# A change to a kernel

A Trainium2 kernel in Tile. Each change is traced through the code before it is run; then its result is given, and at the end why.

## The inputs

From the reference program:

~~~python
D_MODEL = 1024
BATCH = 1
SEQ = 512
DEPTH = 2
N_A_LAYERS = DEPTH // 2
N_B_LAYERS = DEPTH - N_A_LAYERS
SSM_GROUP = 16
SSM_GROUPS = D_MODEL // SSM_GROUP
SSM_STATE = 64
DT_MIN = 1e-3
DT_MAX = 1e-1
HEAD_DIM = 64
N_HEADS = D_MODEL // HEAD_DIM
DILATED_BRANCHES = ((128, 1), (512, 4), (2048, 16))
N_BRANCHES = len(DILATED_BRANCHES)
BRANCH_WIDTH = N_HEADS * HEAD_DIM
Q_WIDTH = N_BRANCHES * BRANCH_WIDTH
D_FF = 4 * D_MODEL
BLOCK = 128
EPS = 1e-6
NEG = -1e30
kernel_name = "yoco_s5_dilated_attn_hybrid"
_drawn_inputs = setup_inputs
def setup_inputs(seed: int = 0) -> dict:
    key = jax.random.key(seed)
    ks = jax.random.split(key, 24)
    f32 = jnp.float32
    def nrm(k, shape, std):
        return jax.random.normal(k, shape, f32) * std
    n_idx = jnp.arange(SSM_STATE, dtype=f32)
    gp = (N_A_LAYERS, SSM_GROUPS, SSM_STATE)
    return {
        "x": nrm(ks[0], (BATCH, SEQ, D_MODEL), 1.0),
        "c": nrm(ks[1], (BATCH, D_MODEL), 1.0),
        "ln_g": 1.0 + nrm(ks[2], (DEPTH, 2, D_MODEL), 0.02),
        "ada_w": nrm(ks[3], (DEPTH, 2, D_MODEL, 3 * D_MODEL), 0.5 * D_MODEL ** -0.5),
        "ada_b": nrm(ks[4], (DEPTH, 2, 3 * D_MODEL), 0.02),
        "ssm_lam_re": -0.5 + nrm(ks[5], gp, 0.01),
        "ssm_lam_im": math.pi * n_idx + nrm(ks[6], gp, 0.01),
        "ssm_log_dt": jax.random.uniform(ks[7], (N_A_LAYERS, SSM_GROUPS), f32, math.log(DT_MIN), math.log(DT_MAX)),
        "ssm_b_re": nrm(ks[8], gp + (SSM_GROUP,), (2 * SSM_GROUP) ** -0.5),
        "ssm_b_im": nrm(ks[9], gp + (SSM_GROUP,), (2 * SSM_GROUP) ** -0.5),
        "ssm_c_re": nrm(ks[10], (N_A_LAYERS, SSM_GROUPS, SSM_GROUP, SSM_STATE), 0.5),
        "ssm_c_im": nrm(ks[11], (N_A_LAYERS, SSM_GROUPS, SSM_GROUP, SSM_STATE), 0.5),
        "ssm_d": nrm(ks[12], (N_A_LAYERS, D_MODEL), 1.0),
        "ssm_w_glu": nrm(ks[13], (N_A_LAYERS, D_MODEL, 2 * D_MODEL), D_MODEL ** -0.5),
        "kv_g": 1.0 + nrm(ks[14], (D_MODEL,), 0.02),
        "kv_ada_w": nrm(ks[15], (D_MODEL, 2 * D_MODEL), 0.5 * D_MODEL ** -0.5),
        "kv_ada_b": nrm(ks[16], (2 * D_MODEL,), 0.02),
        "w_kv": nrm(ks[17], (D_MODEL, 2 * Q_WIDTH), D_MODEL ** -0.5),
        "attn_w_q": nrm(ks[18], (N_B_LAYERS, D_MODEL, Q_WIDTH), D_MODEL ** -0.5),
        "attn_w_o": nrm(ks[19], (N_B_LAYERS, BRANCH_WIDTH, D_MODEL), BRANCH_WIDTH ** -0.5),
        "mlp_w1": nrm(ks[20], (DEPTH, D_MODEL, D_FF), D_MODEL ** -0.5),
        "mlp_w2": nrm(ks[21], (DEPTH, D_FF, D_MODEL), D_FF ** -0.5),
        "final_g": 1.0 + nrm(ks[22], (D_MODEL,), 0.02),
    }
def setup_inputs(seed=0):
    import zlib
    import numpy as np
    out = dict(_drawn_inputs(seed))
    spreads = {}
    factors = {'ln_g': 4.254, 'ssm_lam_re': 8.0, 'kv_g': 8.0, 'kv_ada_b': 8.0, 'final_g': 2.835}
    for name, (base, spread) in spreads.items():
        noise = np.random.default_rng([zlib.crc32(name.encode()), seed]).standard_normal(out[name].shape)
        drawn = base * np.exp(spread * noise) if base else spread * noise
        out[name] = __import__('jax').numpy.asarray(drawn.astype(out[name].dtype))
    for name, factor in factors.items():
        out[name] = (out[name] * factor).astype(out[name].dtype)
    return out
~~~

## The kernel

This version passes the check below. Parts that the changes do not touch are left out, as marked.

~~~python
import math
from contextlib import ExitStack
import concourse.bass as bass
import concourse.tile as tile
from concourse import mybir
from concourse._compat import with_exitstack
F32 = mybir.dt.float32
F32R = mybir.dt.float32r
AF = mybir.ActivationFunctionType
ALU = mybir.AluOpType
P = 128
D = 1024
KT = D // P
T = 512
FF = 4 * D
L = 8
NC = T // L
GI = 32
EPS = 1e-6
MAGIC = 1.5 * 2.0 ** 23
TWO_PI_1 = 6.28125
TWO_PI_2 = 0.0019350051879882812
TWO_PI_3 = 2.0 * math.pi - TWO_PI_1 - TWO_PI_2
NEG = -1e30
C_ID = 0
C_ONE = 128
# ... lines 27 to 33 stand in the diff
    c = np.zeros((P, C_N), np.float32)
    i = np.arange(P)
    c[i, C_ID + i] = 1.0
    c[:, C_ONE:C_ONE + P] = 1.0
    c[i, C_SWAP + i] = 1.0
    c[i, C_SWAP + (i + 64) % P] = 1.0
    c[:, C_SG] = np.where(i < 64, -1.0, 1.0)
    c[:, C_SG + 1] = -c[:, C_SG]
    for e in range(2):
# ... lines 43 to 48 stand in the diff
    for qb in range(4):
        n = 32 * (qb + 1)
        jq = (qb * 32 + ii)[:, None]
        jk = np.arange(n)[None]
        m2 = jk <= jq
        m3 = m2 & ((jq - jk) % 4 == 0)
        dist = (4 * ii + r)[:, None] - np.arange(P)[None]
        parts = [m2, m3, dist >= 0] + ([dist + P <= P] if qb else [])
        ms.append(np.where(np.concatenate(parts, 1), 0.0, NEG).astype(np.float32))
    return {"cst": c, "msk": np.concatenate(ms, 1)}
class Trunk:
# ... lines 60 to 66 left out
    def t(self, shape, tag, bufs=1, dt=F32):
        self.n += 1
        return self.sb.tile(shape, dt, name=f"{tag}_{self.n}", tag=tag, bufs=bufs)
    def w(self, shape, dt=F32):
        return self.t(shape, "W", 13, dt)
    def hid(self, shape, dt=F32):
        return self.t(shape, "hid", 4, dt)
    def mm_ps(self):
        self.n += 1
        return self.ps.tile([P, 512], F32, name=f"mm{self.n}", tag="mm", bufs=4)
    def aux_ps(self):
        self.n += 1
        return self.ps.tile([P, 512], F32, name=f"aux{self.n}", tag="aux", bufs=4)
    def setup(self):
        nc, a = self.nc, self.a
        self.cst = self.t([P, C_N], "cst")
        nc.sync.dma_start(self.cst, a["cst"])
        self.ident = self.cst[:, C_ID:C_ID + P]
        self.ones = self.cst[:, C_ONE:C_ONE + P]
        self.swap = self.cst[:, C_SWAP:C_SWAP + P]
        self.eps = self.t([P, 1], "eps")
        nc.vector.memset(self.eps, EPS)
        crow = self.t([KT, P], "crow")
        nc.sync.dma_start(crow, a["c"][0].rearrange("(k p) -> k p", p=P))
        pt = self.aux_ps()
        nc.tensor.transpose(pt[:, 0:KT], crow, self.ident[0:KT, 0:KT])
        ex = self.t([P, KT], "cex")
        nc.scalar.activation(ex, pt[:, 0:KT], AF.Exp, scale=-1.0)
        nc.vector.tensor_scalar(ex, ex, 1.0, None, ALU.add)
        nc.vector.reciprocal(ex, ex)
        self.cs = self.t([P, KT], "cs")
        nc.vector.tensor_tensor(self.cs, pt[:, 0:KT], ex, ALU.mult)
    def vectors(self):
        nc, a = self.nc, self.a
        self.vec = {}
        rows = [("ln_g", a["ln_g"].rearrange("l n (k p) -> (l n k) p", p=P), 32),
                ("kv_g", a["kv_g"].rearrange("(k p) -> k p", p=P), 8),
                ("final_g", a["final_g"].rearrange("(k p) -> k p", p=P), 8),
                ("kv_b", a["kv_ada_b"].rearrange("(k p) -> k p", p=P), 16),
                ("ada_b", a["ada_b"].rearrange("l n (k p) -> (l n k) p", p=P), 96)]
        groups = [rows[:4], rows[4:]]
        for gi, grp in enumerate(groups):
            n = sum(r[2] for r in grp)
            nat = self.t([n, P], f"vnat{gi}")
            o = 0
            for _, ap, m in grp:
                nc.sync.dma_start(nat[o:o + m], ap)
                o += m
            pt = self.aux_ps()
            nc.tensor.transpose(pt[:, 0:n], nat, self.ident[0:n, 0:n])
            col = self.t([P, n], f"vcol{gi}")
            nc.vector.tensor_copy(col, pt[:, 0:n])
            o = 0
            for name, _, m in grp:
                self.vec[name] = col[:, o:o + m]
                o += m
    def load_x(self):
        nc, a = self.nc, self.a
        xn = [self.hid([P, 4, 512]) for _ in range(2)]
        xv = a["x"][0].rearrange("(c i l) (s f) -> i s c l f", i=2, l=4, s=2)
        for i in range(2):
            for s in range(2):
                nc.sync.dma_start(xn[i][s * 64:(s + 1) * 64], xv[i, s])
        self.x_nat = xn
        self.h = [self.t([P, T], f"h{k}") for k in range(KT)]
# ... lines 132 to 145 stand in the diff
            nc.scalar.activation(junk, xn[l // 4][:, l % 4], AF.Square, accum_out=ss[:, l:l + 1])
        pt = self.aux_ps()
        nc.tensor.matmul(pt[:, 0:L], self.swap, ss, start=True, stop=True)
# ... lines 149 to 206 stand in the diff
        eng.tensor_tensor(outr, outr, tmp, ALU.subtract)
        eng.tensor_tensor(outi, ar, bi, ALU.mult)
        eng.tensor_tensor(tmp, ai, br, ALU.mult)
        eng.tensor_tensor(outi, outi, tmp, ALU.add)
    def ssm_params(self):
        nc, a = self.nc, self.a
        v = nc.vector
        G = 64
        ld = self.t([G, 1], "ld")
        nc.sync.dma_start(ld, a["ssm_log_dt"][0].unsqueeze(1))
        lam = self.t([G, 2, G], "lam")
# ... lines 218 to 235 stand in the diff
        (LR, LI, CS, SN, R8, CR, CI) = [q[:, i] for i in range(7)]
        x = qx[0:G, 14:24]
        (RD, TH, X0, X1, X2, X3, RR, C0, S0, X4) = [x[:, i] for i in range(10)]
        def two(y):
            return y.unsqueeze(1).broadcast_to([G, 2, G])
        v.tensor_scalar(RD, lre, ld, None, ALU.mult)
        v.tensor_scalar(TH, lim, ld, None, ALU.mult)
        nc.scalar.activation(RR, RD, AF.Exp)
        nc.scalar.activation(R8, two(RD), AF.Exp, scale=float(L))
        v.tensor_scalar(X0, TH, 1.0 / (2.0 * math.pi), MAGIC, ALU.mult, ALU.add)
        v.tensor_scalar(X0, X0, -MAGIC, None, ALU.add)
        for cst in (TWO_PI_1, TWO_PI_2, TWO_PI_3):
            v.scalar_tensor_tensor(TH, X0, -cst, TH, ALU.mult, ALU.add)
        v.tensor_scalar(TH, TH, 3.1415925, -3.1415925, ALU.min, ALU.max)
        nc.scalar.activation(X1, TH, AF.Sin, scale=0.5)
# ... lines 251 to 253 left out
        v.tensor_tensor(X2, X2, X3, ALU.add)
        v.reciprocal(X2, X2)
        v.tensor_tensor(X1, X1, X1, ALU.mult)
        v.tensor_scalar(C0, X1, -2.0, 1.0, ALU.mult, ALU.add)
# ... lines 258 to 262 left out
        v.tensor_scalar(X0, l1, -1.0, None, ALU.add)
        v.tensor_tensor(X1, X0, lre, ALU.mult)
        v.tensor_tensor(X3, l2, lim, ALU.mult)
        v.tensor_tensor(X1, X1, X3, ALU.add)
        v.tensor_tensor(CR, two(X1), two(X2), ALU.mult)
        v.tensor_tensor(X1, l2, lre, ALU.mult)
        v.tensor_tensor(X3, X0, lim, ALU.mult)
        v.tensor_tensor(X1, X1, X3, ALU.subtract)
        v.tensor_tensor(CI, two(X1), two(X2), ALU.mult)
        pt = self.aux_ps().rearrange("p (i g) -> p i g", g=G)
        for i in range(7):
            nc.tensor.transpose(pt[:, i], q[:, i].rearrange("g s n -> g (s n)"), self.ident[0:G, 0:G])
        pw = self.w([P, 4, 8, G])
        pwr, pwi, pcr, pci = [pw[:, i] for i in range(4)]
# ... lines 277 to 284 stand in the diff
            v.tensor_copy(rq[rows], pt[rows, 2:5, s * GI:(s + 1) * GI])
        n = 1
        while n < 8:
            br = pwr[:, n - 1:n].broadcast_to([P, n, G])
# ... lines 289 to 333 stand in the diff
        et = ew[:, 0:32].rearrange("p x g -> p (x g)").rearrange("p (g x) -> p g x", g=GI)
        src = (rq[:, 0], rq[:, 1])
        for j in range(3):
            self.cmul(eng, sq[:, j, 0], sq[:, j, 1], src[0], src[1], src[0], src[1], et[:, :, j])
            src = (sq[:, j, 0], sq[:, j, 1])
        eng.memset(er[:, :, 0], 1.0)
        eng.memset(ei[:, :, 0], 0.0)
        eng.tensor_copy(er[:, :, 1], src[0])
        eng.tensor_copy(ei[:, :, 1], src[1])
        n = 1
        while n < NC - 1:
            m = min(n, NC - 1 - n)
            br = er[:, :, n:n + 1].broadcast_to([P, GI, m])
            bi = ei[:, :, n:n + 1].broadcast_to([P, GI, m])
            self.cmul(eng, er[:, :, n + 1:n + m + 1], ei[:, :, n + 1:n + m + 1],
# ... lines 349 to 398 stand in the diff
                for q_ in range(4):
                    g = j * 4 + q_
                    o = pk[q_ * 32:(q_ + 1) * 32, j]
                    if i == 0:
                        nc.tensor.matmul(o, bz[:, g, 16:48], q[:, g, 0:8].rearrange("p l c -> p (l c)"),
                                         start=True, stop=False)
                    elif i == 1:
                        nc.tensor.matmul(o[:, 16:], bz[:, g, 0:32], q[:, g, 0:7].rearrange("p l c -> p (l c)"),
                                         start=False, stop=False)
# ... lines 408 to 414 stand in the diff
            if z0:
# ... lines 416 to 430 stand in the diff
            for gi in range(8):
                for s in range(2):
                    nc.tensor.matmul(d[s * 64:(s + 1) * 64, gi], pT[:, s * 8 + gi, i * 64:(i + 1) * 64],
# ... lines 434 to 441 stand in the diff
        v.tensor_tensor(zr, zr, tm, ALU.add)
        v.tensor_tensor(zi, di, er, ALU.mult)
        v.tensor_tensor(tm, dr, ei, ALU.mult)
        v.tensor_tensor(zi, zi, tm, ALU.subtract)
# ... lines 446 to 467 stand in the diff
                gi = hb * 4 + jj
                for s in range(2):
                    g = s * 8 + gi
                    nc.tensor.matmul(py[s * 64:(s + 1) * 64, jj], ut[:, gi, s * 64:(s + 1) * 64],
# ... lines 472 to 481 stand in the diff
            pt = self.aux_ps().rearrange("p (r s c) -> p r s c", r=4, s=2)
            for r in range(4):
                nc.tensor.transpose(pt[:, r], y[:, hb * 4 + r].rearrange("p g c -> p (g c)"), self.ident)
            for s in range(2):
                zv = z[s].rearrange("p (c l) -> p l c", l=L)
                nc.scalar.activation(zv[:, hb * 4:hb * 4 + 4], pt[:, :, s, :], AF.Gelu_apprx_tanh)
        uz = self.t([P, 4, T], f"uz{ft}", dt=F32R)
        for s in range(2):
            uh, ul = uz[:, 2 * s], uz[:, 2 * s + 1]
            nc.scalar.copy(uh, z[s])
            nc.vector.tensor_tensor(ul, z[s], uh.bitcast(F32), ALU.subtract)
            self.z[ft + 4 * s] = (uh, ul)
    def weights(self, aps):
        nc = self.nc
        raw = self.w([P, KT, 256])
# ... lines 497 to 501 left out
        wh = self.w([P, KT, 256], F32R)
        wl = self.w([P, KT, 256], F32R)
        nc.scalar.copy(wh, raw)
        nc.vector.tensor_tensor(wl, raw, wh.bitcast(F32), ALU.subtract)
        return wh, wl
    def linear(self, w, u, outs, order=range(KT)):
        nc = self.nc
        wh, wl = w
        for i, o in enumerate(outs):
            cs = slice(i * P, (i + 1) * P)
            for k in order:
                uh, ul = u[k]
                nc.tensor.matmul(o, wh[:, k, cs], uh, start=(k == order[0]), stop=False)
                nc.tensor.matmul(o, wh[:, k, cs], ul, start=False, stop=False)
                nc.tensor.matmul(o, wl[:, k, cs], uh, start=False, stop=(k == order[-1]))
# ... lines 517 to 519 left out
    def h_add(self, k, src, gate, stats):
        nc = self.nc
        nc.vector.scalar_tensor_tensor(self.h[k], src, gate[:, k:k + 1], self.h[k], ALU.mult, ALU.add)
        if stats:
            self.square(k)
    def square(self, k):
# ... lines 526 to 529 left out
        else:
            t = self.t([P, T], "sg", 2)
            nc.scalar.activation(t, self.h[k], AF.Square)
            nc.vector.tensor_tensor(self.sq, self.sq, t, ALU.add)
    def glu(self, gate):
        nc = self.nc
        w = self.a["ssm_w_glu"][0]
        u = [self.z[k] for k in range(KT)]
        for ob in range(KT):
            wt = self.weights([w[:, ob * P:(ob + 1) * P], w[:, D + ob * P:D + (ob + 1) * P]])
            pv, pg = self.mm_ps(), self.mm_ps()
            self.linear(wt, u, [pv, pg], (0, 4, 1, 5, 2, 6, 3, 7))
            sg = self.t([P, T], "sg", 2)
            nc.scalar.activation(sg, pg, AF.Sigmoid)
            nc.vector.tensor_tensor(sg, pv, sg, ALU.mult)
            self.h_add(ob, sg, gate, True)
            self.side(2)
    def rstd(self):
        nc = self.nc
        pt = self.mm_ps()
        nc.tensor.matmul(pt, self.ones, self.sq, start=True, stop=True)
        r = self.t([P, T], "rstd")
        nc.scalar.activation(r, pt, AF.Sqrt, bias=self.eps, scale=1.0 / D)
        nc.vector.reciprocal(r, r)
        return r
    def gain(self, g, scale, tag):
        o = self.t([P, KT], tag)
        self.nc.vector.scalar_tensor_tensor(o, scale, 1.0, g, ALU.add, ALU.mult)
        return o
    def modulate(self, r, g, shift, uh, ul):
        nc = self.nc
        for k in range(KT):
            t = self.t([P, T], "sg", 2)
# ... lines 563 to 566 left out
    def u_tiles(self):
        uz = [self.t([P, 4, T], f"uz{k}", dt=F32R) for k in range(4)]
        return [uz[k % 4][:, k // 4 * 2] for k in range(KT)], [uz[k % 4][:, k // 4 * 2 + 1] for k in range(KT)]
    def mlp(self, layer, r, ada):
        nc = self.nc
        a = self.a
        lng = self.vec["ln_g"][:, (layer * 2 + 1) * 8:(layer * 2 + 2) * 8]
# ... lines 574 to 577 left out
        for q in range(4):
            hh = [self.hid([P, 4, T], F32R) for _ in range(2)]
            hl = [self.hid([P, 4, T], F32R) for _ in range(2)]
            for c in range(4):
                c0 = q * D + c * 256
                wt = self.weights([w1[:, c0:c0 + 256]])
# ... lines 584 to 595 left out
            for c in range(4):
                wt = self.weights([w2[q * D:(q + 1) * D, c * 256:c * 256 + 256]])
# ... lines 598 to 604 left out
        self.msk = self.t([P, sum(M_W)], "msk", dt=mybir.dt.bfloat16)
# ... lines 606 to 608 left out
    def attn_unit(self, qb, hd, kq, v, po, pt_sb):
# ... lines 610 to 621 left out
        for b in (1, 2):
# ... lines 623 to 625 left out
            for r in range(4):
                nc.tensor.matmul(ps[r * 32:(r + 1) * 32, (b - 1) * n:b * n], qv[rows, r, qb * 32:(qb + 1) * 32],
                                 kv_[rows, r, 0:n], start=True, stop=True,
                                 tile_position=(hd % 2 * 64, r * 32))
        o = sum(M_W[:qb])
        st = self.t([P, 4], "st", 4)
# ... lines 632 to 638 left out
        pp = self.aux_ps().rearrange("p (i x) -> p i x", i=4)
# ... lines 640 to 643 left out
        pt = pt_sb.rearrange("p (i x) -> p i x", i=4)
# ... lines 645 to 658 left out
    def attention(self, r, adaq, adakv):
        nc, a = self.nc, self.a
        gq = self.gain(self.vec["ln_g"][:, 16:24], adaq[:, 8:16], "gq")
# ... lines 662 to 672 left out
        def proj_v(quad):
            v = []
            for b in range(3):
                wt = self.weights([wk[:, 3 * D + b * D + quad * 256:3 * D + b * D + quad * 256 + 256]])
# ... lines 677 to 680 left out
                for half in range(2):
                    ps = self.mm_ps().rearrange("p (t n) -> p t n", t=2)
                    for j in range(2):
                        tb = half * 2 + j
# ... lines 685 to 696 left out
        def proj_kq(pair):
            ta = self.w([P, 4, T])
            tb_ = self.w([P, 4, T])
            kq = [(ta[:, 0], ta[:, 1]), (ta[:, 2], ta[:, 3]), (tb_[:, 0], tb_[:, 1])]
            for b in range(3):
                c0 = b * D + pair * P
                wt = self.weights([wk[:, c0:c0 + P], wq[:, c0:c0 + P]])
                pk, pq = self.mm_ps(), self.mm_ps()
                self.linear((wt[0][:, :, 0:P], wt[1][:, :, 0:P]), ukv, [pk])
                self.linear((wt[0][:, :, P:], wt[1][:, :, P:]), uq, [pq])
                nc.scalar.copy(kq[b][0], pk)
# ... lines 708 to 713 left out
        def attn(pair, kq, pts, v):
            po = self.aux_ps()
            i = 0
            for qb in range(4):
                for hd in (2 * pair, 2 * pair + 1):
                    self.attn_unit(qb, hd, kq, v, po, pts[i % 2])
                    i += 1
            o = self.t([P, T], f"h{pair}")
            nc.vector.tensor_copy(o.rearrange("p (b i r) -> p b r i", b=4, r=4),
                                  po.rearrange("p (b r i) -> p b r i", b=4, r=4))
# ... lines 724 to 726 left out
        for pair in range(KT):
# ... lines 728 to 735 left out
        for k in range(KT):
            nc.scalar.copy(oh[k], ow[k])
            nc.vector.tensor_tensor(ol[k], ow[k], oh[k].bitcast(F32), ALU.subtract)
        uo = list(zip(oh, ol))
        self.h = [self.t([P, T], f"h{k}") for k in range(KT)]
        for k in range(KT):
            nc.sync.dma_start(self.h[k], hs[k])
        for c in range(4):
            wt = self.weights([wo[:, c * 256:c * 256 + 256]])
            ps = [self.mm_ps(), self.mm_ps()]
            self.linear(wt, uo, ps)
            for j in range(2):
                self.h_add(c * 2 + j, ps[j], adaq[:, 16:24], True)
    def final(self, r):
        nc = self.nc
        g = self.vec["final_g"]
        f = []
        for k in range(KT):
            if k % 4 == 0:
                ft = self.w([P, 4, T])
            t = ft[:, k % 4]
            nc.vector.scalar_tensor_tensor(t, self.h[k], g[:, k:k + 1], r, ALU.mult, ALU.mult)
            f.append(t)
        for tb in range(4):
            o = self.w([P, D])
            for hf in range(2):
                pt = self.aux_ps().rearrange("p (k x) -> p k x", k=4)
                for k in range(4):
                    nc.tensor.transpose(pt[:, k], f[hf * 4 + k][:, tb * P:(tb + 1) * P], self.ident)
                cp = nc.scalar.copy if hf else nc.vector.tensor_copy
                cp(o[:, hf * 512:(hf + 1) * 512], pt.rearrange("p k x -> p (k x)"))
            nc.sync.dma_start(self.out[0, tb * P:(tb + 1) * P], o)
    def ada_jobs(self, w, ncols, b, tag):
        nc = self.nc
        o = self.t([P, ncols // P], tag)
        def job(c0):
            raw = self.w([P, KT, 256])
            nc.sync.dma_start(raw, w[:, c0:c0 + 256].rearrange("(k p) n -> p k n", p=P))
            acc = self.t([P, 256], "aacc", 2)
            nc.vector.tensor_scalar(acc, raw[:, 0], self.cs[:, 0:1], None, ALU.mult)
            for k in range(1, KT):
                nc.vector.scalar_tensor_tensor(acc, raw[:, k], self.cs[:, k:k + 1], acc, ALU.mult, ALU.add)
            pa = self.aux_ps()
            for j in range(2):
                nc.tensor.matmul(pa[:, j:j + 1], acc[:, j * P:(j + 1) * P], self.ones[:, 0:1], start=True, stop=True)
            k0 = c0 // P
            nc.vector.tensor_tensor(o[:, k0:k0 + 2], pa[:, 0:2], b[:, k0:k0 + 2], ALU.add)
        for c0 in range(0, ncols, 256):
            self.jobs.append(lambda c0=c0: job(c0))
        return o
    def run(self):
        nc, a = self.nc, self.a
# ... lines 788 to 813 stand in the diff
            return
        self.side(len(self.jobs))
        adaq = self.ada_jobs(a["ada_w"][1, 0], 3 * D, ab[:, 48:72], "ada10")
        adakv = self.ada_jobs(a["kv_ada_w"], 2 * D, self.vec["kv_b"], "adakv")
        ada11 = self.ada_jobs(a["ada_w"][1, 1], 3 * D, ab[:, 72:96], "ada11")
        self.mlp(0, self.rstd(), ada01)
        if stop == "h2":
            return
        self.side(len(self.jobs))
        self.masks()
        self.attention(self.rstd(), adaq, adakv)
        if stop == "h3":
            return
        self.mlp(1, self.rstd(), ada11)
        if stop == "h4":
            return
        self.final(self.rstd())
# ... lines 831 to 833 left out
_INS = ["x", "c", "ln_g", "ada_w", "ada_b", "ssm_lam_re", "ssm_lam_im", "ssm_log_dt", "ssm_b_re", "ssm_b_im",
        "ssm_c_re", "ssm_c_im", "ssm_d", "ssm_w_glu", "kv_g", "kv_ada_w", "kv_ada_b", "w_kv",
        "attn_w_q", "attn_w_o", "mlp_w1", "mlp_w2", "final_g"]
def kernel(**inputs):
# ... lines 838 to 851 left out
    out = nc.dram_tensor("out_0_dram", (1, T, D), F32, kind="ExternalOutput").ap()
# ... lines 853 to 856 left out
~~~

## The check

Each version is built for the chip and then run in the instruction-level simulator with its race detector on. The run must end, and the outputs must be finite and agree with the reference within bounds. A version can fail by a data race, a semaphore race, a deadlock, NaN or inf, wrong values, a read of memory that it has not written, or a refusal by the build. The simulator fills memory that was never written with NaN and refuses most reads of bytes that still belong to an earlier tile. Tile gives a tile its slot at its first write; tiles of one tag take their slots in the order in which the code first writes them, while other ready work may be reordered; a deadlock over slots is found when the kernel is built. The race detector takes semaphore waits and drains, with what follows from them, as order. Queue order serves between TensorE's matmuls and transposes, except in the row-tile case below; on another engine it does not order a compute instruction's write after an earlier compute instruction's read, whatever the distance. It also counts as data races, when nothing orders them, two engines on one PSUM bank and 32-partition quadrant, reads included; two matmuls from different row tiles of one tiling mode into one bank and quadrant; and two Pool instructions in which different Q7 cores both read or both write the same 16 partitions, the cores being counted from each operand's start partition. A wait on an engine's compute instruction covers its earlier compute instructions. Most reads of SBUF or PSUM bytes last written under another tensor's name are refused, padding included.

## Change 1, to the kernel above

~~~diff
--- before.py
+++ after.py
@@ -27,7 +27,9 @@
 C_SWAP = 256
 C_DK = 384
 C_SG = 416
-C_N = 418
+C_REP = 418
+C_MSK = 546
+C_N = 562
 M_W = [64 * (qb + 1) + (256 if qb else 128) for qb in range(4)]
 def _constants():
     import numpy as np
@@ -43,6 +45,10 @@
         for ch in range(16):
             w = e
             c[e * 16 + ch, C_DK + w * 16 + ch] = 1.0
+    for j in range(4):
+        for r in range(16):
+            c[32 * j + r, C_REP + r:C_REP + P:16] = 1.0
+    c[i, C_MSK + i % 16] = 1.0
     q = np.arange(P)
     r, ii = q // 32, q % 32
     ms = []
@@ -132,14 +138,6 @@
     def norm_x(self):
         nc = self.nc
         xn = self.x_nat
-        for ft in range(4):
-            for hb in range(2):
-                pt = self.aux_ps().rearrange("p (r s c) -> p r s c", r=4, s=2)
-                for r in range(4):
-                    nc.tensor.transpose(pt[:, r], xn[hb][:, r, ft * P:(ft + 1) * P], self.ident)
-                for s in range(2):
-                    hv = self.h[ft + 4 * s].rearrange("p (c l) -> p l c", l=L)
-                    nc.scalar.copy(hv[:, hb * 4:hb * 4 + 4], pt[:, :, s, :])
         ss = self.t([P, L], "ss")
         junk = self.t([P, 512], "sqs")
         for l in range(L):
@@ -149,58 +147,78 @@
         rs = self.t([P, L], "rs")
         nc.scalar.activation(rs, pt[:, 0:L], AF.Sqrt, bias=self.eps, scale=1.0 / D)
         nc.vector.reciprocal(rs, rs)
-        for l in range(L):
-            xl = xn[l // 4][:, l % 4]
-            nc.scalar.activation(xl, xl, AF.Identity, scale=rs[:, l:l + 1])
-    def ada_bcast(self):
+        self.xg = []
+        for hf in range(2):
+            xg = self.w([P, 16, L, 16])
+            for l in range(L):
+                nc.scalar.activation(xg[:, :, l], xn[l // 4][:, l % 4, hf * 256:(hf + 1) * 256]
+                                     .rearrange("p (g c) -> p g c", c=16), AF.Identity, scale=rs[:, l:l + 1])
+            self.xg.append(xg)
+    def transpose_x(self, ft):
+        nc = self.nc
+        for hb in range(2):
+            pt = self.mm_ps().rearrange("p (r s c) -> p r s c", r=4, s=2)
+            for r in range(4):
+                nc.tensor.transpose(pt[:, r], self.x_nat[hb][:, r, ft * P:(ft + 1) * P], self.ident)
+            for s in range(2):
+                hv = self.h[ft + 4 * s].rearrange("p (c l) -> p l c", l=L)
+                nc.scalar.copy(hv[:, hb * 4:hb * 4 + 4], pt[:, :, s, :])
+    def spread_vectors(self):
+        nc = self.nc
+        m = self.t([P, 3, KT], "ada0")
+        nc.vector.tensor_copy(m[:, 0:2].rearrange("p i k -> p (i k)"), self.vec["ada_b"][:, 0:16])
+        nc.vector.tensor_copy(m[:, 2], self.vec["ln_g"][:, 0:8])
+        po = self.aux_ps()
+        for j in range(8):
+            nc.tensor.matmul(po[0:32, j * 24:(j + 1) * 24], self.cst[:, C_ID + j * 16:C_ID + (j + 2) * 16],
+                             m.rearrange("p i k -> p (i k)"), start=True, stop=True)
+        self.spread = self.t([32, 3, 8, 8], "spread")
+        nc.vector.tensor_copy(self.spread.rearrange("p i k j -> p j i k"),
+                              po[0:32, 0:192].rearrange("p (j i k) -> p j i k", j=8, i=3))
+    def ada_first(self):
         nc, a = self.nc, self.a
-        cb = self.t([P, KT, 64], "cb")
-        nc.vector.tensor_copy(cb, self.cs.unsqueeze(2).broadcast_to([P, KT, 64]))
-        srcs = [a["ada_b"][0, 0, 0:D], a["ada_b"][0, 0, D:2 * D], a["ln_g"][0, 0]]
+        cb = self.t([P, KT, 32], "cb")
+        nc.vector.tensor_copy(cb, self.cs.unsqueeze(2).broadcast_to([P, KT, 32]))
         w = a["ada_w"][0, 0].rearrange("(k p) n -> k p n", p=P)
-        psh, psc = self.mm_ps(), self.mm_ps()
+        pa = self.aux_ps()
         for k in range(KT):
-            wt = self.t([P, 2, 2, 512], f"uz{k % 4}")
-            nc.sync.dma_start(wt.rearrange("p i s n -> p (i s n)"), w[k, :, 0:2 * D])
-            for i, o in enumerate((psh, psc)):
-                for s in range(2):
-                    nc.tensor.matmul(o[s * 64:(s + 1) * 64], cb[:, k, :], wt[:, i, s],
-                                     start=(k == 0), stop=(k == KT - 1))
-        bb = self.gq
-        for i, s_ in enumerate(srcs[:2]):
-            for s in range(2):
-                ap = s_[s * 512:(s + 1) * 512].unsqueeze(0).broadcast_to([64, 512])
-                nc.sync.dma_start(bb[s * 64:(s + 1) * 64, i], ap)
-        sh, g = bb[:, 0], bb[:, 1]
-        lg = self.t([P, 512], "sg", 2)
-        for s in range(2):
-            ap = srcs[2][s * 512:(s + 1) * 512].unsqueeze(0).broadcast_to([64, 512])
-            nc.sync.dma_start(lg[s * 64:(s + 1) * 64], ap)
-        nc.vector.tensor_tensor(sh, psh, sh, ALU.add)
-        nc.vector.scalar_tensor_tensor(g, psc, 1.0, g, ALU.add, ALU.add)
-        nc.vector.tensor_tensor(g, g, lg, ALU.mult)
-        self.mod = (sh, g)
+            wt = self.w([P, 4, 512]) if k % 3 == 2 else self.t([P, 4, 512], f"uz{k % 3 * 3}")
+            nc.sync.dma_start(wt.rearrange("p i n -> p (i n)"), w[k, :, 0:2 * D])
+            for i in range(4):
+                nc.tensor.matmul(pa[i * 32:(i + 1) * 32], cb[:, k], wt[:, i], start=(k == 0), stop=(k == KT - 1),
+                                 tile_position=(0, i * 32))
+        msk = self.cst[:, C_MSK:C_MSK + 16].unsqueeze(1).broadcast_to([P, GI, 16])
+        sel = self.t([P, GI, 16], "sg", 2)
+        nc.vector.tensor_tensor(sel, pa.rearrange("p (g c) -> p g c", c=16), msk, ALU.mult)
+        red = self.t([P, GI], "red")
+        nc.vector.tensor_reduce(red, sel, mybir.AxisListType.X, ALU.add)
+        rep = self.cst[:, C_REP:C_REP + P]
+        sp = self.spread.rearrange("p i k j -> p (i k j)")
+        pm = self.aux_ps()
+        nc.tensor.matmul(pm[:, 0:192], rep[0:32], sp, start=True, stop=False)
+        for i in range(4):
+            r = slice(i * 32, i * 32 + 32)
+            nc.tensor.matmul(pm[:, i * 32:(i + 1) * 32], rep[r], red[r], start=False, stop=(i == 3),
+                             tile_position=(i * 32, 0))
+        self.mod = self.t([P, 2, 64], "mod")
+        nc.vector.tensor_copy(self.mod[:, 0], pm[:, 0:64])
+        lng = self.t([P, 64], "lng0")
+        nc.vector.tensor_copy(lng, pm[:, 128:192])
+        nc.vector.scalar_tensor_tensor(self.mod[:, 1], pm[:, 64:128], 1.0, lng, ALU.add, ALU.mult)
     def ssm_in(self, ft):
         nc = self.nc
-        fs = slice(ft * P, (ft + 1) * P)
-        sh, g = self.mod[0][:, fs], self.mod[1][:, fs]
-        uu = self.w([P, 2, 8, P])
-        un = uu[:, 0].rearrange("p g (l c) -> p g l c", c=16)
-        for i, xt in enumerate(self.x_nat):
-            xs = xt[:, :, fs]
-            nc.vector.tensor_tensor(xs, xs, g.unsqueeze(1).broadcast_to([P, 4, P]), ALU.mult)
-            nc.vector.tensor_tensor(un[:, :, i * 4:i * 4 + 4].rearrange("p g l c -> p l g c"),
-                                    xs.rearrange("p l (g c) -> p l g c", c=16),
-                                    sh.rearrange("p (g c) -> p g c", c=16).unsqueeze(1).broadcast_to([P, 4, 8, 16]),
-                                    ALU.add)
-        ut = uu[:, 1]
+        ut = self.unit[ft]["uu"][:, 0]
+        xg = self.xg[ft // 2]
         for hb in range(2):
             pt = self.mm_ps().rearrange("p (g x) -> p g x", g=4)
             for j in range(4):
-                gi = hb * 4 + j
-                nc.tensor.transpose(pt[:, j], un[:, gi].rearrange("p l c -> p (l c)"), self.ident)
-            nc.scalar.copy(ut[:, hb * 4:hb * 4 + 4], pt)
-        return ut, uu[:, 0].rearrange("p g x -> p (g x)")
+                g = ft % 2 * 8 + hb * 4 + j
+                nc.tensor.transpose(pt[:, j], xg[:, g].rearrange("p l c -> p (l c)"), self.ident)
+            sh, g = [self.mod[:, i].rearrange("p (s f g) -> p f g s", s=2, f=4)[:, ft, hb * 4:hb * 4 + 4]
+                     .unsqueeze(3).broadcast_to([P, 4, 2, NC]) for i in range(2)]
+            uv = ut[:, hb * 4:hb * 4 + 4].rearrange("p g (s c) -> p g s c", s=2)
+            nc.vector.tensor_tensor(uv, pt.rearrange("p g (s c) -> p g s c", s=2), g, ALU.mult)
+            nc.vector.tensor_tensor(uv, uv, sh, ALU.add)
     def cmul(self, eng, outr, outi, ar, ai, br, bi, tmp):
         eng.tensor_tensor(outr, ar, br, ALU.mult)
         eng.tensor_tensor(tmp, ai, bi, ALU.mult)
@@ -218,18 +236,16 @@
         nc.sync.dma_start(lam[:, 0], a["ssm_lam_re"][0])
         nc.sync.dma_start(lam[:, 1], a["ssm_lam_im"][0])
         lre, lim = lam[:, 0], lam[:, 1]
-        bn = [self.t([G, 2, 1024], f"uz{i}") for i in range(2)]
-        cn = [self.t([G, 16, 2, G], f"uz{i + 2}") for i in range(2)]
-        for j in range(2):
-            for i, nm in enumerate(("re", "im")):
-                nc.sync.dma_start(bn[j][:, i ^ j], a["ssm_b_" + nm][0].rearrange("g n c -> g (n c)"))
-        for j in range(2):
-            for i, nm in enumerate(("re", "im")):
-                nc.sync.dma_start(cn[j][:, :, i ^ j], a["ssm_c_" + nm][0])
+        bn = self.t([G, 2, 1024], "uz1")
+        cn = self.t([G, 16, 2, G], "uz2")
+        for i, nm in enumerate(("re", "im")):
+            nc.sync.dma_start(bn[:, i], a["ssm_b_" + nm][0].rearrange("g n c -> g (n c)"))
+        for i, nm in enumerate(("re", "im")):
+            nc.sync.dma_start(cn[:, :, i], a["ssm_c_" + nm][0])
+        self.load_x()
         dn = self.t([G, 2, 16], "dn")
         for e in range(2):
             nc.sync.dma_start(dn[:, e], a["ssm_d"][0].rearrange("(g c) -> g c", c=16))
-        self.load_x()
         nc.scalar.activation(ld, ld, AF.Exp)
         qx = self.w([P, 32, G])
         q = qx[0:G, 0:14].rearrange("p (i j) n -> p i j n", j=2)
@@ -277,8 +293,10 @@
         tmp = qx[:, 24:28]
         v.tensor_copy(pwr[:, 0], pt[:, 0])
         v.tensor_copy(pwi[:, 0], pt[:, 1])
-        v.tensor_copy(pcr[:, 7], pt[:, 5])
-        v.tensor_copy(pci[:, 7], pt[:, 6])
+        pc0 = self.t([P, 2, G], "pc0")
+        v.tensor_copy(pc0[:, 0], pt[:, 5])
+        v.tensor_copy(pc0[:, 1], pt[:, 6])
+        self.cmul(v, pcr[:, 7], pci[:, 7], pc0[:, 0], pc0[:, 1], pwr[:, 0], pwi[:, 0], tmp[:, 0])
         rq = self.t([P, 3, GI], "rq")
         for s in range(2):
             rows = slice(s * 64, s * 64 + 64)
@@ -289,45 +307,41 @@
             bi = pwi[:, n - 1:n].broadcast_to([P, n, G])
             lo, hi = slice(8 - 2 * n, 8 - n), slice(8 - n, 8)
             self.cmul(v, pcr[:, lo], pci[:, lo], pcr[:, hi], pci[:, hi], br, bi, tmp[:, 0:n])
-            self.cmul(v, pwr[:, n:2 * n], pwi[:, n:2 * n], pwr[:, 0:n], pwi[:, 0:n], br, bi, tmp[:, 0:n])
+            m = min(n, 7 - n)
+            self.cmul(v, pwr[:, n:n + m], pwi[:, n:n + m], pwr[:, 0:m], pwi[:, 0:m], br[:, 0:m], bi[:, 0:m],
+                      tmp[:, 0:m])
             n *= 2
-        self.pw = (pwr, pwi, pcr, pci)
+        self.pw = (pwr, pwi, pcr, pci, pc0[:, 0], pc0[:, 1])
         bc = [self.w([P, 2, G, 16]) for _ in range(2)]
         self.bT, self.cT = bc
-        sg = self.cst[:, C_SG:C_SG + 2]
-        for nat, o, isb in ((bn, bc[0], True), (cn, bc[1], False)):
-            for j in range(2):
-                vw = nat[j].rearrange("g i (n c) -> g c (i n)", c=16) if isb else \
-                    nat[j].rearrange("g c i n -> g c (i n)")
-                for hb in range(2):
-                    pt = self.aux_ps().rearrange("p (c g) -> p c g", g=G)
-                    for ch in range(8):
-                        nc.tensor.transpose(pt[:, ch], vw[:, hb * 8 + ch], self.ident[0:G, 0:G])
+        for vw, o, sgn in ((bn.rearrange("g i (n c) -> g c (i n)", c=16), bc[0], ((1, 1), (-1, 1))),
+                           (cn.rearrange("g c i n -> g c (i n)"), bc[1], ((1, -1), (1, 1)))):
+            for hb in range(2):
+                pt = self.aux_ps().rearrange("p (c g) -> p c g", g=G)
+                for ch in range(8):
+                    nc.tensor.transpose(pt[:, ch], vw[:, hb * 8 + ch], self.ident[0:G, 0:G])
+                pv = pt.rearrange("p c g -> p g c")
+                for j in range(2):
                     ov = o[:, j, :, hb * 8:hb * 8 + 8]
-                    pv = pt.rearrange("p c g -> p g c")
-                    if isb and j == 1:
-                        nc.scalar.activation(ov, pv, AF.Identity, scale=sg[:, 0:1])
-                    elif not isb and j == 0:
-                        nc.scalar.activation(ov, pv, AF.Identity, scale=sg[:, 1:2])
-                    else:
+                    if j == 0 and sgn[j] == (1, 1):
                         nc.scalar.copy(ov, pv)
-        self.gq = self.w([P, 4, 512])
-        self.q8 = self.gq[:, 2:4].rearrange("p i n -> p (i n)").rearrange("p (g c) -> p g c", c=16)
-        ew = self.w([P, 64, GI])
-        t8 = [ew[:, 32 + 16 * i:48 + 16 * i].rearrange("p x g -> p (x g)").rearrange("p (g c) -> p g c", c=16)
-              for i in range(2)]
-        for i in range(2):
-            g8 = slice(i * 32, i * 32 + 32)
-            v.tensor_tensor(self.q8[:, g8], pwr[:, 7, g8].unsqueeze(2).broadcast_to([P, 32, 16]),
-                            self.cT[:, 0, g8], ALU.mult)
-            v.tensor_tensor(t8[i], pwi[:, 7, g8].unsqueeze(2).broadcast_to([P, 32, 16]),
-                            self.cT[:, 1, g8], ALU.mult)
-            v.tensor_tensor(self.q8[:, g8], self.q8[:, g8], t8[i], ALU.subtract)
+                        continue
+                    for i in range(2):
+                        od, pd = ov[i * 64:i * 64 + 64], pv[(i ^ j) * 64:(i ^ j) * 64 + 64]
+                        if sgn[j][i] == 1:
+                            nc.scalar.copy(od, pd)
+                        else:
+                            nc.scalar.mul(od, pd, -1.0)
         pt = self.aux_ps()
         nc.tensor.transpose(pt[0:32, 0:G], dn.rearrange("g e c -> g (e c)"), self.ident[0:G, 0:G])
         self.dT = self.t([32, G], "dT")
         v.tensor_copy(self.dT, pt[0:32, 0:G])
-        eng = nc.vector
+        self.rq = rq
+        self.r8 = rq[:, 2]
+    def ssm_rot(self):
+        eng = self.nc.vector
+        rq = self.rq
+        ew = self.w([P, 40, GI])
         er = self.hid([P, GI, NC])
         ei = self.hid([P, GI, NC])
         sq = ew[:, 32:40].rearrange("p (j i) g -> p j i g", i=2)
@@ -349,50 +363,62 @@
                       er[:, :, 1:m + 1], ei[:, :, 1:m + 1], br, bi, et[:, :, 0:m])
             n += m
         self.rot = (er, ei)
-        self.r8 = rq[:, 2]
-    def ssm_tables(self, ft, peng, qeng):
-        nc = self.nc
-        v = nc.vector
-        pwr, pwi, pcr, pci = self.pw
-        def pw4(x, s, n):
-            g = s * GI + ft * 8
-            return x[:, 0:n, g:g + 8].rearrange("p l g -> p g l").unsqueeze(3).broadcast_to([P, 8, n, 16])
-        def ch4(x, i, s, n):
-            g = s * GI + ft * 8
-            return x[:, i, g:g + 8].unsqueeze(2).broadcast_to([P, 8, n, 16])
+    def pw4(self, i, ft, s, n):
+        g = s * GI + ft * 8
+        return self.pw[i][:, 0:n, g:g + 8].rearrange("p l g -> p g l").unsqueeze(3).broadcast_to([P, 8, n, 16])
+    def ch4(self, x, i, ft, s, n):
+        g = s * GI + ft * 8
+        return x[:, i, g:g + 8].unsqueeze(2).broadcast_to([P, 8, n, 16])
+    def ssm_p(self, ft, engs):
+        nc = self.nc
+        u = self.unit[ft] = {}
         pp = self.w([P, 16, 8, 16])
-        tp = self.w([P, 16, 8, 16])
-        for s in range(2):
+        pT = u["pT"] = self.w([P, 16, P])
+        u["zs"] = self.w([P, 4, 8, NC])
+        u["uu"] = self.w([P, 2, 8, P])
+        for s, eng in enumerate(engs):
             g8 = slice(s * 8, s * 8 + 8)
-            peng.tensor_tensor(pp[:, g8], pw4(pcr, s, 8), ch4(self.bT, 0, s, 8), ALU.mult)
-            peng.tensor_tensor(tp[:, g8], pw4(pci, s, 8), ch4(self.bT, 1, s, 8), ALU.mult)
-            peng.tensor_tensor(pp[:, g8], pp[:, g8], tp[:, g8], ALU.add)
-        tw = self.w([P, 2048])
-        bz = tw[:, 1024:1792].rearrange("p (g x) -> p g x", g=16)
-        nc.vector.memset(bz[:, :, 0:16], 0.0)
-        nc.vector.memset(bz[:, :, 32:48], 0.0)
-        nc.scalar.copy(bz[:, :, 16:32], pp[:, :, 7])
-        q = self.w([P, 16, 8, 16])
-        tq = tw[:, 0:896].rearrange("p (g l c) -> p g l c", g=8, c=16)
-        for s in range(2):
-            g8 = slice(s * 8, s * 8 + 8)
-            qs = q[:, g8, 1:8]
-            qeng.tensor_tensor(qs, pw4(pwr, s, 7), ch4(self.cT, 0, s, 7), ALU.mult)
-            qeng.tensor_tensor(tq, pw4(pwi, s, 7), ch4(self.cT, 1, s, 7), ALU.mult)
-            qeng.tensor_tensor(qs, qs, tq, ALU.subtract)
-        dk = self.t([32, 16, 32], "rstd")
-        for s in range(2):
-            g = s * GI + ft * 8
-            g8 = slice(s * 8, s * 8 + 8)
-            nc.scalar.copy(q[:, g8, 0], self.cT[:, 0, g:g + 8])
-            qeng.tensor_tensor(dk[:, g8], self.dT[:, g:g + 8].unsqueeze(2).broadcast_to([32, 8, 32]),
-                               self.cst[0:32, C_DK:C_DK + 32].unsqueeze(1).broadcast_to([32, 8, 32]), ALU.mult)
-        pT = self.w([P, 16, P])
+            tp = u["zs"][:, 2 * s:2 * s + 2].rearrange("p i g c -> p (i g c)").rearrange("p (g l c) -> p g l c", g=8, c=16)
+            eng.tensor_tensor(pp[:, g8], self.pw4(2, ft, s, 8), self.ch4(self.bT, 0, ft, s, 8), ALU.mult)
+            eng.tensor_tensor(tp, self.pw4(3, ft, s, 8), self.ch4(self.bT, 1, ft, s, 8), ALU.mult)
+            eng.tensor_tensor(pp[:, g8], pp[:, g8], tp, ALU.add)
         for hb in range(4):
             pt = self.aux_ps().rearrange("p (g x) -> p g x", g=4)
             for j in range(4):
                 nc.tensor.transpose(pt[:, j], pp[:, hb * 4 + j].rearrange("p l c -> p (l c)"), self.ident)
             nc.scalar.copy(pT[:, hb * 4:hb * 4 + 4], pt)
+    def ssm_q(self, ft, eng):
+        nc = self.nc
+        u = self.unit[ft]
+        bz = u["bz"] = self.t([P, 16, 48], "msk")
+        eng.memset(bz[:, :, 0:16], 0.0)
+        eng.memset(bz[:, :, 32:48], 0.0)
+        q = u["q"] = self.t([P, 16, 8, 16], f"uz{ft + 1}") if ft < 3 else self.w([P, 16, 8, 16])
+        fl = u["uu"][:, 1].rearrange("p g x -> p (g x)")
+        for s in range(2):
+            g = s * GI + ft * 8
+            g8 = slice(s * 8, s * 8 + 8)
+            b8 = bz[:, g8, 16:32]
+            tb = fl[:, 896:1024].rearrange("p (g c) -> p g c", c=16)
+            c0 = [self.pw[4 + i][:, g:g + 8].unsqueeze(2).broadcast_to([P, 8, 16]) for i in range(2)]
+            eng.tensor_tensor(b8, c0[0], self.bT[:, 0, g:g + 8], ALU.mult)
+            eng.tensor_tensor(tb, c0[1], self.bT[:, 1, g:g + 8], ALU.mult)
+            eng.tensor_tensor(b8, b8, tb, ALU.add)
+            nc.scalar.copy(q[:, g8, 0], self.cT[:, 0, g:g + 8])
+            qs = q[:, g8, 1:8]
+            tq = fl[:, 0:896].rearrange("p (g l c) -> p g l c", g=8, c=16)
+            eng.tensor_tensor(qs, self.pw4(0, ft, s, 7), self.ch4(self.cT, 0, ft, s, 7), ALU.mult)
+            eng.tensor_tensor(tq, self.pw4(1, ft, s, 7), self.ch4(self.cT, 1, ft, s, 7), ALU.mult)
+            eng.tensor_tensor(qs, qs, tq, ALU.subtract)
+        dk = u["dk"] = self.t([32, 16, 32], "rstd")
+        for s in range(2):
+            g = s * GI + ft * 8
+            eng.tensor_tensor(dk[:, s * 8:s * 8 + 8], self.dT[:, g:g + 8].unsqueeze(2).broadcast_to([32, 8, 32]),
+                              self.cst[0:32, C_DK:C_DK + 32].unsqueeze(1).broadcast_to([32, 8, 32]), ALU.mult)
+    def ssm_k(self, ft):
+        nc = self.nc
+        u = self.unit[ft]
+        bz, q, dk = u["bz"], u["q"], u["dk"]
         pk = self.aux_ps().rearrange("p (j x) -> p j x", j=4)
         for j in range(4):
             for i in range(3):
@@ -408,7 +434,7 @@
                     else:
                         nc.tensor.matmul(o[:, 0:32], self.ident[0:32, 0:32], dk[:, g],
                                          start=False, stop=True, tile_position=(0, q_ * 32))
-        mt = self.w([P, 4, 4, P])
+        mt = u["mt"] = self.w([P, 4, 4, P])
         for a_ in range(4):
             z0 = 2 * a_ * 16
             ar = slice(a_ * 32, (a_ + 1) * 32)
@@ -416,15 +442,16 @@
                 nc.gpsimd.memset(mt[ar, :, :, 0:z0], 0.0)
             for q_ in range(4):
                 nc.scalar.copy(mt[ar, q_, :, z0:], pk[q_ * 32:(q_ + 1) * 32, :, 0:P - z0])
-        return q, pT, mt
-    def ssm_scan(self, ft, ut, pT):
+    def ssm_scan(self, ft, eng):
         nc = self.nc
         v = nc.vector
+        u = self.unit[ft]
+        ut, pT = u["uu"][:, 0], u["pT"]
         gs = slice(ft * 8, ft * 8 + 8)
         er, ei = [x[:, gs] for x in self.rot]
         rt = self.t([P, 8, NC], "sqs")
-        nc.gpsimd.memset(rt[:, :, 0], 0.0)
-        nc.gpsimd.tensor_copy(rt[:, :, 1:], self.r8[:, gs].unsqueeze(2).broadcast_to([P, 8, NC - 1]))
+        nc.scalar.copy(rt, self.r8[:, gs].unsqueeze(2).broadcast_to([P, 8, NC]))
+        v.memset(rt[:, :, 0], 0.0)
         pd = []
         for i in range(2):
             d = self.mm_ps().rearrange("p (g c) -> p g c", g=8)
@@ -434,8 +461,7 @@
                                      ut[:, gi, s * 64:(s + 1) * 64], start=True, stop=True)
             pd.append(d)
         dr, di = pd
-        zs = self.w([P, 4, 8, NC])
-        zr, zi, wr, wi = [zs[:, i] for i in range(4)]
+        zr, zi, wr, wi = [u["zs"][:, i] for i in range(4)]
         tm = self.t([P, 8, NC], "sg", 2)
         v.tensor_tensor(zr, dr, er, ALU.mult)
         v.tensor_tensor(tm, di, ei, ALU.mult)
@@ -446,22 +472,23 @@
         fl = "p g c -> p (g c)"
         for z, w in ((zr, wr), (zi, wi)):
             v.tensor_tensor_scan(w.rearrange(fl), rt.rearrange(fl), z.rearrange(fl), 0.0, ALU.mult, ALU.add)
-        S = zs[:, 0:2].rearrange("p i g c -> p (i g c)").rearrange("p (g s c) -> p g s c", s=2, c=NC)
-        nc.gpsimd.memset(S[:, :, :, 0], 0.0)
+        S = u["S"] = u["zs"][:, 0:2].rearrange("p i g c -> p (i g c)").rearrange("p (g s c) -> p g s c", s=2, c=NC)
+        v.memset(S[:, :, :, 0], 0.0)
         n = NC - 1
         wr, wi, er, ei = [x[:, :, 0:n] for x in (wr, wi, er, ei)]
-        ta = self.t([P, 8, NC], "sg", 2)[:, :, 0:n]
-        tb = tm[:, :, 0:n]
         for i, (a1, b1, op) in enumerate(((er, ei, ALU.subtract), (ei, er, ALU.add))):
-            v.tensor_tensor(ta, wr, a1, ALU.mult)
-            v.tensor_tensor(tb, wi, b1, ALU.mult)
+            ta = self.t([P, 8, NC], "sg", 2)[:, :, 0:n]
+            tb = self.t([P, 8, NC], "sg", 2)[:, :, 0:n]
+            eng.tensor_tensor(ta, wr, a1, ALU.mult)
+            eng.tensor_tensor(tb, wi, b1, ALU.mult)
             for s in range(2):
                 rows = slice(s * 64, s * 64 + 64)
                 v.tensor_tensor(S[i * 64:i * 64 + 64, :, s, 1:], ta[rows], tb[rows], op)
-        return S
-    def ssm_out(self, ft, ut, q, mt, S, y):
-        nc = self.nc
-        y = y.rearrange("p (l g c) -> p l g c", l=L, c=16)
+    def ssm_out(self, ft):
+        nc = self.nc
+        u = self.unit[ft]
+        ut, S, q, mt = u["uu"][:, 0], u["S"], u["q"], u["mt"]
+        y = u["zs"][:, 2:4].rearrange("p i g c -> p (i g c)").rearrange("p (l g c) -> p l g c", l=L, c=16)
         for hb in range(2):
             py = self.aux_ps().rearrange("p (g x) -> p g x", g=4)
             for jj in range(4):
@@ -472,10 +499,8 @@
                                      mt[:, g % 4, g // 4], start=True, stop=False)
                 for s in range(2):
                     g = s * 8 + gi
-                    o = py[s * 64:(s + 1) * 64, jj]
-                    nc.tensor.matmul(o[:, 0:112], S[:, gi, s], q[:, g, 1:8].rearrange("p l c -> p (l c)"),
-                                     start=False, stop=False)
-                    nc.tensor.matmul(o[:, 112:], S[:, gi, s], self.q8[:, s * GI + ft * 8 + gi], start=False, stop=True)
+                    nc.tensor.matmul(py[s * 64:(s + 1) * 64, jj], S[:, gi, s],
+                                     q[:, g].rearrange("p l c -> p (l c)"), start=False, stop=True)
             nc.scalar.copy(y[:, :, hb * 4:hb * 4 + 4], py.rearrange("p g (l c) -> p l g c", l=L))
         z = [self.t([P, T], "sg", 2) for _ in range(2)]
         for hb in range(2):
@@ -788,26 +813,46 @@
         stop = getattr(self, "stop", None)
         self.jobs = []
         self.setup()
+        self.z = [None] * KT
+        self.unit = [None] * 4
+        pool, dve = nc.gpsimd, nc.vector
         self.ssm_params()
+        self.vectors()
         self.norm_x()
-        self.vectors()
+        self.spread_vectors()
         ab = self.vec["ada_b"]
+        self.ada_first()
+        self.ssm_p(0, (dve, pool))
+        self.ssm_rot()
+        self.ssm_q(0, pool)
+        self.transpose_x(0)
+        self.transpose_x(1)
+        self.ssm_in(0)
+        self.ssm_scan(0, dve)
+        self.ssm_p(1, (dve, dve))
+        self.ssm_k(0)
+        self.ssm_q(1, pool)
+        self.ssm_in(1)
+        self.ssm_scan(1, dve)
+        self.ssm_p(2, (dve, dve))
+        self.ssm_out(0)
+        self.ssm_k(1)
+        self.ssm_q(2, pool)
+        self.transpose_x(2)
+        self.transpose_x(3)
+        self.ssm_in(2)
+        self.ssm_scan(2, dve)
+        self.ssm_p(3, (dve, dve))
+        self.ssm_out(1)
+        self.ssm_k(2)
+        self.ssm_q(3, pool)
+        self.ssm_in(3)
+        self.ssm_scan(3, dve)
+        self.ssm_out(2)
+        self.ssm_k(3)
+        self.ssm_out(3)
         gate = self.ada_jobs(a["ada_w"][0, 0][:, 2 * D:], D, ab[:, 16:24], "ada00")
         ada01 = self.ada_jobs(a["ada_w"][0, 1], 3 * D, ab[:, 24:48], "ada01")
-        self.ada_bcast()
-        self.z = [None] * KT
-        pool, dve = nc.gpsimd, nc.vector
-        tb, io, st = [None] * 4, [None] * 4, [None] * 4
-        tb[0] = self.ssm_tables(0, dve, dve)
-        tb[1] = self.ssm_tables(1, pool, pool)
-        for ft in range(4):
-            io[ft] = self.ssm_in(ft)
-            st[ft] = self.ssm_scan(ft, io[ft][0], tb[ft][1])
-            if ft:
-                self.ssm_out(ft - 1, io[ft - 1][0], tb[ft - 1][0], tb[ft - 1][2], st[ft - 1], io[ft - 1][1])
-            if 0 < ft < 3:
-                tb[ft + 1] = self.ssm_tables(ft + 1, pool, pool)
-        self.ssm_out(3, io[3][0], tb[3][0], tb[3][2], st[3], io[3][1])
         self.side(4)
         self.glu(gate)
         if stop == "h1":
~~~

### Trace

1. Hunks in diff order.
- Constants: `C_N` 418 to 562; `C_REP` (128 columns) and `C_MSK` (16).
- `norm_x`: transposes to `self.h` leave, `xg` (two `W` tiles) enters, `transpose_x` is new (`mm` banks, reads `x_nat`).
- `spread_vectors`, `ada_first`: `aux` banks `po`, `pa`, `pm`; tags `ada0`, `spread`, `cb`, `uz0`, `uz3`, `W`, `sg`, `red`, `mod`, `lng0`.
- `ssm_in`: transposes `xg`, modulates out of PSUM into `uu[:, 0]`.
- `ssm_params`: one `bn`, one `cn`, `pc0`, shifted powers, partition-swapping copies; `q8` leaves.
- `ssm_rot`, `ssm_p`, `ssm_q`, `ssm_k`: the tables split; `bz` in tag `msk`, `q` in `uz1..3` or `W`.
- `ssm_scan`, `ssm_out`: `zs` reused, one matmul over `q[:, g]`.
- `run`: new order.

2. Constants. `c[32 * j + r, C_REP + r:C_REP + P:16] = 1.0` for r in 0..15: row 32j+r has ones in columns m with m%16 = r, and rows 32j+16..31 are zero. The slice ends at `C_REP + P` = 546 = `C_MSK`. `C_MSK`+16 = 562 = `C_N`. This closes.

3. `norm_x`. `x_nat` is no longer scaled in place, so does `transpose_x` still get raw x? The activations write `xg` only, and read `xn`. Half hf holds groups hf*16..+15; `xg[ft // 2]` with `ft % 2 * 8 + hb * 4 + j` gives for ft=3 groups 8..15 of half 1, features 384..511 of each 512. Correct. `self.h` is complete after `transpose_x(3)`, before `glu` adds to it.

4. `spread_vectors`. For j=7 the stationary slice is columns 112..143, past the identity into the ones. Rows 0..15 of `po` receive channels 0..15 of group j; rows 16..31 receive the next group, or for j=7 column sums, all finite. Rows 16..31 of `rep` are zero, so those values vanish. Each matmul has `start=True` over disjoint 24-column ranges with no later accumulation; cleared bits leave data intact. `spread` is indexed (i, k, j), and k*8+j is the group number. This closes.

5. `ada_first`, first half. `pa[i * 32:(i + 1) * 32]` uses K=128, M=32 with `tile_position=(0, i * 32)`: four column tiles, one quadrant each. `start=(k == 0)` clears only its own quadrant, so the four groups do not disturb each other. All 32 rows of quadrant i carry c·w for columns i*512..+511. `sel` keeps channel p%16, and the reduce gives `red[p, g]`, g in 0..31. i=0,1 are the shift halves and i=2,3 the scale halves. The values are right, with one PSUM input per Vector instruction.

6. `ada_first`, second half:
`nc.tensor.matmul(pm[:, 0:192], rep[0:32], sp, start=True, stop=False)`
then, for i in 0..3, `nc.tensor.matmul(pm[:, i * 32:(i + 1) * 32], rep[r], red[r], start=False, stop=(i == 3), tile_position=(i * 32, 0))`.
Arithmetic: the first sets the bits of columns 0..191 in all quadrants; the others add into columns 0..127, which is shift plus bias and scale plus bias. Numerically sound if the writes happen one after another.

7. Is their order guaranteed? Each has K=32 and M=128. Row tiles: the first operand starts at partition 0, so row tile 0; the loop uses row tiles 0, 32, 64, 96. All five are of one mode (32 rows by 128 columns). All write the single 2 KiB bank `pm` over all four quadrants. The Trainium skill's PSUM page says different row tiles cannot access the same PSUM bank at the same time and that software must synchronise them; it reports error 1004 or silently wrong sums for this pattern.

8. Does a wait separate them? `red` is one tile written by one `tensor_reduce`; `rep` is from the constant DMA; `sp` from one copy. Once the i=0 matmul has met its wait on `red`, i=1, 2 and 3 have no new producer. They all run on TensorE, where Tile gives a pair of writes queue order only, and no semaphore. No other engine touches `pm` until the copy to `self.mod`. So i=1 (row tile 32, columns 32..63) and i=2 (row tile 64, columns 64..95) are unordered in one bank and quadrant. Disjoint columns do not help, since the check counts bank and quadrant. Moreover i=1 adds to the same bytes that row tile 0 wrote in the first matmul. This is a data race on every schedule.

9. Does other code show another use of mixed rows? `ssm_k` ends with `tile_position=(0, q_ * 32)` at K=32, always row 0, beside K=128 matmuls, which is a different mode. `attn_unit` uses row `hd % 2 * 64`, fixed across its r loop. Neither printed loop changes row tile within one bank, so they do not excuse step 7.

10. Could the build stop earlier, over `W` (13 slots)? Long-lived: `pw`, `bT`, `cT`, two `xg` = 5. At `ssm_p(2)`: `zs`, `uu`, `mt` of unit 0 and `zs`, `uu` of unit 1 give 10; `pp`, `zs`, `pT` of unit 2 make 13. `uu` of unit 2 is first written in `ssm_q(2)`, after `ssm_out(0)` has freed three. At `ssm_p(3)`, `xg[0]` is gone: 4+5+3 = 12. At `ssm_q(3)`: 4+3+3+`q` = 11. No cycle.

11. Other tags. `uz1`: `bn`, then `q` of unit 0, then the `uz1` output of `ssm_out(1)`, after `ssm_out(0)` last read `q`. `uz2`, `uz3` follow the same pattern. `bz` is 16*48*4 = 3072 bytes and the mask is 1536 bf16 = 3072, so tag `msk` does not grow. `sg` with two slots: `tm`, then `ta`/`tb` per trip, each freed in order. New small tiles add under 4 KiB while `cb` gives back 1 KiB; the total cannot be formed from the printed lines.

12. Algebra of the tables. `pcr[:, 7]` is now `pc0` times the first power, so P gains one power and the state too; `ssm_out` uses powers 0..7 in place of 1..8. `bz` uses `pc0` without the extra power. For n=4, m=3, so power index 7 is unwritten, and `pw4(0, ft, s, 7)` reads only 0..6. The sign pairs (-1, 1) and (1, -1) match the removed `C_SG` scales. `ssm_in` reads `mod` at s*32+ft*8+g with partition l*16+c, which is right.

13. Weighing. Slots, values and first writes close as far as printed. The one fault is the `pm` accumulation across row tiles 0, 32, 64, 96 in one bank, unordered on every schedule. The forecast is a data race reported by the detector in `ada_first`.

Verdict before the run: it fails with a data race (chance of passing: 6 in 100).

### Result

The version failed with a data race.

~~~text
PsumBankConflict: PSUM bank conflict (core 0): PE WRITE(aux62_370) and the earlier PE WRITE(aux62_370) both use PSUM bank 0, partitions 0-31, and nothing orders them: the earlier instruction is PE instruction #151 and engine PE is only synchronized with PE instructions through #133. PSUM collision: two Tensor Engine matmuls from different row tiles (stationary operands at SBUF partitions 0 and 32, tiling mode 32x128) write the same PSUM bank quadrant (partitions 0-127 and 0-127) without ordering. The PE array runs different row tiles of one tiling mode concurrently; on trn2 this is NRT error 1004 (PSUM_COLLISION) at 4 or more fp32 columns per matmul and silently wrong sums at 1-2 columns.
Prior Instruction I-372 :  PE Matmult wait:S[DVE_49]>=114 out=[dt.float32@aux62_370_set:[[512, 128], [1, 32]]] in=[dt.float32@red_61_368_set:[[32, 32], [1, 32]], dt.float32@cst_1_63_set+418:[[562, 32], [1, 128]]] start_tensor_calc=False stop_tensor_calc=False tile_size=(32, 128) tile_position=(0, 0) 
Current Instruction I-373 :  PE Matmult out=[dt.float32@aux62_370_set+32:[[512, 128], [1, 32]]] in=[dt.float32@red_61_368_set+1024:[[32, 32], [1, 32]], dt.float32@cst_1_63_set+18402:[[562, 32], [1, 128]]] start_tensor_calc=False stop_tensor_calc=False tile_size=(32, 128) tile_position=(32, 0) 
~~~

## Trying a fix

Step 7, with step 8, found this fault. I-372 and I-373 are the loop's i=0 and i=1 matmuls on `red` and `rep` into `pm` (`aux62_370`, bank 0). Their row tiles are 0 and 32 of mode 32x128, and only I-372 carries a wait. A repair must keep one row tile for all adds.

~~~diff
--- before.py
+++ after.py
@@ -191,14 +191,14 @@
         sel = self.t([P, GI, 16], "sg", 2)
         nc.vector.tensor_tensor(sel, pa.rearrange("p (g c) -> p g c", c=16), msk, ALU.mult)
-        red = self.t([P, GI], "red")
-        nc.vector.tensor_reduce(red, sel, mybir.AxisListType.X, ALU.add)
+        red = self.t([P, 4, GI], "cb")
+        nc.vector.memset(red, 0.0)
+        for i in range(4):
+            r = slice(i * 32, i * 32 + 32)
+            nc.vector.tensor_reduce(red[r, i], sel[r], mybir.AxisListType.X, ALU.add)
         rep = self.cst[:, C_REP:C_REP + P]
         sp = self.spread.rearrange("p i k j -> p (i k j)")
         pm = self.aux_ps()
         nc.tensor.matmul(pm[:, 0:192], rep[0:32], sp, start=True, stop=False)
-        for i in range(4):
-            r = slice(i * 32, i * 32 + 32)
-            nc.tensor.matmul(pm[:, i * 32:(i + 1) * 32], rep[r], red[r], start=False, stop=(i == 3),
-                             tile_position=(i * 32, 0))
+        nc.tensor.matmul(pm[:, 0:128], rep, red.rearrange("p i g -> p (i g)"), start=False, stop=True)
         self.mod = self.t([P, 2, 64], "mod")
         nc.vector.tensor_copy(self.mod[:, 0], pm[:, 0:64])
~~~

One K=128 matmul replaces the loop. `red` is zero outside block i of quadrant i, so the sums stay the same, and no second row tile of mode 32x128 writes `pm`; queue order serves between the two matmuls left. `red` takes 512 bytes in the 1024-byte `cb` slot, whose last readers precede the reduce, so no space is added and no cycle arises. The risk is a later fault that the race hid, since the run stopped early. Chance of passing: 82 in 100.

The patched version passed the check.

The run confirms that the race is gone, that the values hold, and that nothing it hid fails the check; the patched version was not run on a chip. The patch cures the fault: one K=128 matmul uses the whole array's rows. It spends a memset and three more reduces on it, and makes the first write of `red` wait for the last readers of `cb`. The sentence that a repair must keep one row tile for all adds was too strict: a PSUM bank of its own for each row tile, with the partial sums added afterwards, or a real wait between the matmuls would also remove the race.

## Why change 1 failed

The deciding rule is in the message and on the Trainium skill's PSUM page: row tiles of one tiling mode run concurrently and must not write one bank and quadrant unordered, and different columns do not help. Before the change, `ada_bcast` accumulated with K=128 matmuls only, and bias and gain were applied on the Vector engine, so no row tiles met in a bank.

A chip would be harmed: at 32 columns per matmul the message and the skill page give error 1004.

The trace in hindsight. Steps 7 and 8 decided it. The reported pair is i=0 with i=1; step 8 named i=1 with i=2, which the same rule covers but the message does not name.

Step 10 is false in "make 13": `ssm_in(1)`, the last reader of `xg[0]`, runs before `ssm_p(2)`, so the long-lived tiles are 4 and the sum is 4+3+2+3 = 12. Its conclusion of no cycle stands.

The pass of the patched version settles, in the build and the simulator, the slot, table and first-write doubts of steps 10 to 12, and the space total that step 11 left open fits. Step 9 stands for the loops that it quotes.

To carry over. When a change issues small-K matmuls at different row positions that write one PSUM bank and quadrant, accumulating or not, check whether anything beyond queue order separates them, since different row tiles of one tiling mode may not write one bank and quadrant at the same time.
